# A change to a kernel

A Trainium2 kernel in raw Bass. Each change is traced through the code before it is run; then its result is given, and at the end why.

## The inputs

From the reference program:

~~~python
D_MODEL = 1024
BATCH = 1
SEQ = 256
DEPTH = 2
DEC_BATCH = 8
DEC_SEQ = 8
PAST_LEN = 2048
PAGE_SIZE = 128
N_MIXERS = 2
N_LAYERS_A = (DEPTH + 1) // 2
N_LAYERS_B = DEPTH // 2
A_HEADS = 8
A_KEY = 128
A_VAL = D_MODEL // A_HEADS
B_HEADS = 4
B_KEY = D_MODEL // 2 // B_HEADS
B_VAL = D_MODEL // B_HEADS
B_GATE_RANK = 16
B_GATE_NORMALIZER = 16.0
CHUNK = 16
MEM_LEN = 256
X_HEADS = 4
X_HEAD_DIM = D_MODEL // X_HEADS
N_EXPERTS = 16
N_GROUPS = 4
EXPERTS_PER_GROUP = N_EXPERTS // N_GROUPS
TOP_K = 2
D_EXPERT = 512
DN_ALPHA = (2 * DEPTH) ** 0.25
DN_BETA = (8 * DEPTH) ** -0.25
LN_EPS = 1e-5
RMS_EPS = 1e-6
A_IN = 2 * A_HEADS * A_KEY + A_HEADS * A_VAL + D_MODEL
B_IN = 2 * B_HEADS * B_KEY + B_HEADS * B_VAL + D_MODEL + B_GATE_RANK
kernel_name = "hgrn2_gla_memxattn_grouped_moe_step"
F32 = jnp.float32
_drawn_inputs = setup_inputs
def setup_inputs(seed: int = 0) -> dict:
    key = jax.random.key(seed)
    ks = iter(jax.random.split(key, 32))
    def nrm(shape, scale):
        return jax.random.normal(next(ks), shape, F32) * scale
    D = D_MODEL
    return {
        "x_prompt": nrm((BATCH, SEQ, D), 1.0),
        "x_sample": nrm((DEC_BATCH, DEC_SEQ, D), 1.0),
        "state_hgrn": nrm((N_LAYERS_A, DEC_BATCH, A_HEADS, A_KEY, A_VAL), 0.5),
        "state_gla": nrm((N_LAYERS_B, DEC_BATCH, B_HEADS, B_KEY, B_VAL), 1.0),
        "cache_mem_k": nrm((DEPTH, DEC_BATCH, MEM_LEN, X_HEADS, X_HEAD_DIM), 1.0),
        "cache_mem_v": nrm((DEPTH, DEC_BATCH, MEM_LEN, X_HEADS, X_HEAD_DIM), 1.0),
        "mem_prompt": nrm((BATCH, MEM_LEN, D), 1.0),
        "hgrn_w_in": nrm((N_LAYERS_A, D, A_IN), D ** -0.5),
        "hgrn_lb_logits": nrm((DEPTH + 1, A_HEADS * A_KEY), 0.1),
        "hgrn_norm_g": 1.0 + nrm((N_LAYERS_A, A_VAL), 0.02),
        "hgrn_w_out": nrm((N_LAYERS_A, A_HEADS * A_VAL, D), DN_BETA * (A_HEADS * A_VAL) ** -0.5),
        "gla_w_in": nrm((N_LAYERS_B, D, B_IN), D ** -0.5),
        "gla_w_gk2": nrm((N_LAYERS_B, B_GATE_RANK, B_HEADS * B_KEY), B_GATE_RANK ** -0.5),
        "gla_b_gk2": nrm((N_LAYERS_B, B_HEADS * B_KEY), 0.02),
        "gla_norm_g": 1.0 + nrm((N_LAYERS_B, B_VAL), 0.02),
        "gla_w_out": nrm((N_LAYERS_B, B_HEADS * B_VAL, D), DN_BETA * (B_HEADS * B_VAL) ** -0.5),
        "xattn_w_q": nrm((DEPTH, D, D), D ** -0.5),
        "xattn_w_kv": nrm((DEPTH, D, 2 * D), D ** -0.5),
        "xattn_w_o": nrm((DEPTH, D, D), DN_BETA * D ** -0.5),
        "router_w": nrm((D, N_EXPERTS), D ** -0.5),
        "router_bias": nrm((N_EXPERTS,), 0.01),
        "moe_w_gate": nrm((DEPTH, N_EXPERTS, D, D_EXPERT), D ** -0.5),
        "moe_w_up": nrm((DEPTH, N_EXPERTS, D, D_EXPERT), D ** -0.5),
        "moe_w_down": nrm((DEPTH, N_EXPERTS, D_EXPERT, D), DN_BETA * D_EXPERT ** -0.5),
        "ln_g": 1.0 + nrm((DEPTH, 3, D), 0.02),
        "ln_b": nrm((DEPTH, 3, D), 0.02),
    }
def setup_inputs(seed=0):
    import zlib
    import numpy as np
    out = dict(_drawn_inputs(seed))
    spreads = {}
    factors = {'hgrn_norm_g': 3.232, 'gla_b_gk2': 6.455, 'gla_norm_g': 8.0}
    for name, (base, spread) in spreads.items():
        noise = np.random.default_rng([zlib.crc32(name.encode()), seed]).standard_normal(out[name].shape)
        drawn = base * np.exp(spread * noise) if base else spread * noise
        out[name] = __import__('jax').numpy.asarray(drawn.astype(out[name].dtype))
    for name, factor in factors.items():
        out[name] = (out[name] * factor).astype(out[name].dtype)
    return out
~~~

## The kernel

This version passes the check below. Parts that the changes do not touch are left out, as marked.

~~~python
from contextlib import ExitStack
import concourse.bass as bass
from concourse import mybir
F32 = mybir.dt.float32
F32R = mybir.dt.float32r
I32 = mybir.dt.int32
U32 = mybir.dt.uint32
ACT = mybir.ActivationFunctionType
ALU = mybir.AluOpType
AX_X = mybir.AxisListType.X
P = 128
D = 1024
KT = D // P
# ... lines 14 to 17 left out
TILES = 3
# ... lines 19 to 29 left out
NB = 512
# ... lines 31 to 43 left out
MR, MH = 8, 4
# ... lines 45 to 111 left out
    return range(X_AFTER.index(db) * n, X_AFTER.index(db) * n + n) if db in X_AFTER else ()
def turn_bank(u, kt):
    return (2, 3, 6, 7)[kt % 4] if u else kt % 4
def live(t):
# ... lines 116 to 123 stand in the diff
    with ExitStack() as ctx:
        def sb(name, shape, dt=F32):
            return ctx.enter_context(nc.sbuf_tensor(name, shape, dt))
# ... lines 127 to 135 left out
        xt_hi = sb("xt_hi", [P, KT, TILES * P], F32R)
        xt_lo = sb("xt_lo", [P, KT, TILES * P], F32R)
        ln_gb = sb("ln_gb", [P, 2, D])
        ident = sb("ident", [P, P])
# ... lines 140 to 142 left out
        before = sb("before", [P, P])
# ... lines 144 to 171 left out
        ps = ctx.enter_context(nc.psum_tensor("ps", [P, 8, 512], F32))
# ... lines 173 to 180 left out
        for l in range(LAYERS):
            H, V, VB, _ = mixer_shape(l)
# ... lines 183 to 231 left out
        xt_ps, xt_h, xt_l, xt_pad = sem("xt_ps"), sem("xt_h"), sem("xt_l"), sem("xt_pad")
# ... lines 233 to 304 left out
        def _(sp):
            def load(k, groups, src, dst=None):
# ... lines 307 to 314 left out
                sp.dma_start(raw[:, slot_of(k)] if dst is None else dst, src).then_inc(loaded[slot_of(k)], 16)
# ... lines 316 to 323 left out
            def dense(first, last, groups):
                for k in range(first, last):
                    l = 0 if k < CHUNKS0 else 1
                    n = k - keys_no(l)
                    if 0 <= n < KV_CHUNKS:
                        kind, n = ("k", n) if n < BATCHES else ("v", n - BATCHES + NH)
                        load(k, groups, memory(l, kind, n), raw[:, slot_of(k)].rearrange("p (t u) c -> p t u c", u=2))
                        if (kind, n) == ("k", 3):
                            values(l, 0)
                        elif (kind, n) == ("k", BATCHES - 1):
                            values(l, 1)
                            values(l, 2)
                        elif (kind, n) == ("v", 4):
                            sp.wait_ge(at_sc, 4 * l + 3)
                            values(l, 5)
                    else:
                        k2 = k - l * KV_CHUNKS - (KV_CHUNKS if n >= KV_CHUNKS else 0)
                        w, col = block_source(k2 // 2)
                        load(k, groups, chunk_of(w, col, k2 % 2))
                        if n == KV_CHUNKS + 1:
                            sp.wait_ge(at_sc, 4 * l + 4)
                            for n in range(6, BATCHES):
                                values(l, n)
            def group(l, base, groups, g, first):
                order = [4, 5, 6, 7, 0, 1, 2, 3] + list(range(MR, GCH)) if first else range(GCH)
                for j in order:
# ... lines 350 to 359 left out
                    elif first and j < NR:
                        sp.wait_ge(w_used, at(base - NR + j + 1, groups, GCH))
                    else:
                        sp.wait_ge(w_used, at(base + j - MR + 1, groups, GCH))
# ... lines 364 to 376 left out
            for l in range(LAYERS):
                H, V, VB, _ = mixer_shape(l)
# ... lines 379 to 414 left out
            for t in range(TILES):
                sp.wait_ge(ln_done, TILES * (3 * LAYERS - 1) + t + 1)
                rows = a["y_prompt"][0, t * P:(t + 1) * P, :] if t < 2 else a["y_sample"].rearrange("b t c -> (b t) c")
                sp.dma_start(rows, x[0:live(t), t, :]).then_inc(y_out, 16)
# ... lines 419 to 424 left out
        def _(pool):
# ... lines 426 to 562 left out
            for l in range(LAYERS):
                H, V, VB, _ = mixer_shape(l)
# ... lines 565 to 591 left out
        def _(act):
            splits = [0]
            def split(k, groups):
# ... lines 595 to 605 left out
                nc.scalar.activation(hi_at(hi_slot(k)), raw_at(r), ACT.Copy).then_inc(w_high, 1)
            def split_expert(l, j, g, first):
                base = CHUNKS0 if l == 0 else CHUNKS1
                act.wait_ge(loaded[j % MR], at(16 * moe_loads_of(l, j), g, 16 * GCH // MR))
                act.wait_ge(w_used, at(base if first and j < MH else base + j - MH + 1, g, GCH))
                nc.scalar.activation(hi_at(j % MH), raw_at(j % MR), ACT.Copy).then_inc(w_high, 1)
            def split_next(n, g):
# ... lines 613 to 615 left out
                nc.scalar.activation(hi_at(hi_slot(k)), raw_at(slot_of(k)), ACT.Copy).then_inc(w_high, 1)
# ... lines 617 to 624 left out
            def transposed(u, hi, tiles, kts):
                for kt in kts:
                    act.wait_ge(xt_ps, 8 * u + kt + 1)
                    nc.scalar.activation(hi[:, kt, 0:tiles * P], ps[:, turn_bank(u, kt), 0:tiles * P], ACT.Copy).then_inc(xt_h, 1)
            def tile_rstd(q, t):
                act.wait_ge(ln_var, TILES * q + t + 1)
                rs = rstd[0:live(t), t:t + 1]
# ... lines 632 to 634 left out
            def tile_sums(l, t, added):
                n, q = live(t), 3 * l + 2
                act.wait_ge(mo[l]["read"], added)
                rows, aside = x[0:n, t, :], st_moe["h"][0:n].rearrange("p e f -> p (e f)")
                nc.scalar.activation(aside, rows, ACT.Copy, scale=-1.0 / D, accum_out=mean_var[0:n, t, 0:1]).then_inc(ln_mean, 1)
# ... lines 640 to 646 left out
            def turned(u, t):
                n = live(t)
                per = NB // n
# ... lines 650 to 656 stand in the diff
                    nc.scalar.activation(st_moe["xn_hi"][:, t, :], x[:, t, :], ACT.Copy).then_inc(mo[q // 3]["xh"], 1)
                tile_rstd(q, 0)
                tile_rstd(q, 1)
                if u:
                    turned(u, 0)
# ... lines 662 to 664 left out
                if u:
                    turned(u, 1)
                    turned(u, 2)
# ... lines 668 to 670 left out
            def gate_exps(l, c):
# ... lines 672 to 674 left out
                hs = slice(4 * c, 4 * c + 4)
# ... lines 676 to 682 left out
            def head_keys(l, h):
                m, n = st_mix[l], l * 8 + h
                act.wait_ge(hd_tr, n + 1)
                nc.scalar.activation(m["kt"][:, n % 2], ps[:, 2, 0:PROMPT], ACT.Copy).then_inc(hd_kt, 1)
                if h:
                    act.wait_ge(hd_km, n)
                nc.scalar.activation(high_low_keys(l)[0:96], ps[0:96, 2, PROMPT:2 * PROMPT].rearrange("p (f k) -> p f k", f=2), ACT.Copy).then_inc(hd_kh, 1)
            def head_rows(l, h):
                V, m, n = mixer_shape(l)[1], st_mix[l], l * 8 + h
                act.wait_ge(hd_in, n + 1)
                nc.scalar.activation(m["os"][:, 0], ps[:, 5, 0:2 * V], ACT.Copy).then_inc(hd_os, 1)
            def head_mid(l, h):
# ... lines 695 to 698 left out
                nc.scalar.activation(m["st"][:, n % 2, 0:V], ps[:, 3, 0:V], ACT.Copy).then_inc(hd_mid, 1)
# ... lines 700 to 707 left out
            def head_norm(l, h):
# ... lines 709 to 717 left out
                nc.scalar.activation(xt_hi[:, h * VB:(h + 1) * VB, 0:NT], m["y"][:], ACT.Copy).then_inc(hd_hi, 1)
            nc.scalar.preload_act_table_set("natural_log_exp_and_others")
            def memory_rows(t, half):
                act.wait_ge(xt_ps, 4 * t + 2 * half + 2)
                nc.scalar.activation(st_kv["mem_hi"][:, 4 * half:4 * half + 4, t * P:(t + 1) * P], ps[:, 4 + 2 * t + half, :].rearrange("p (k s) -> p k s", s=P),
                                     ACT.Copy).then_inc(xt_h, 2)
            def first_piece(kc):
                act.wait_ge(first_in[kc] if kc < 3 else loaded[slot_of(0)], 16)
                nc.scalar.activation(hi_at(hi_slot(0))[:, kc, :], raw_at(slot_of(0))[:, kc, :], ACT.Copy).then_inc(first_high if kc < 3 else w_high, 1)
# ... lines 727 to 735 left out
            for db in range(KV_BLOCKS):
# ... lines 737 to 739 left out
                block_out(db, None, st_kv["out"][:, par], ps[:, 4 * par:4 * par + 2, :], ACT.Copy).then_inc(evac[par], 1)
# ... lines 741 to 743 left out
            nc.scalar.activation(r_hi[:], router[:], ACT.Copy).then_inc(rt_w, 1)
# ... lines 745 to 747 left out
            for l in range(LAYERS):
# ... lines 749 to 753 left out
                def decay_args():
                    act.wait_ge(mx_lr, 1)
                    nc.scalar.activation(m["lr_t"], ps[0:16, 7, 0:NT], ACT.Copy).then_inc(mx_lrc, 1)
# ... lines 757 to 764 left out
                for nb in range(IN_BLOCKS[l]):
# ... lines 766 to 775 left out
                    elif kind == "v":
# ... lines 777 to 783 left out
                        nc.scalar.activation(m["v"][64:P, 2, c * NB:(c + 1) * NB], ps[0:64, 4 * par + 2, :], ACT.Copy).then_inc(v_high, 1)
# ... lines 785 to 815 left out
                for c in range(2):
# ... lines 817 to 819 left out
                    nc.scalar.activation(t_["qs"][:, 4 * c:4 * c + 4, :, 0:8], ps[:, b4:b4 + 4, PROMPT:NT].rearrange("p c (b i) -> p c b i", b=8),
                                         ACT.Copy).then_inc(evac[d2 % 2], 1)
                def keys_out(n):
                    for s in (0, 2):
# ... lines 824 to 826 left out
                        nc.scalar.activation(t_["kt"][:, n % KT_SLOTS, 2 * s:2 * s + 2, :], ps[:, key_bank(n, s), :].rearrange("p (b m) -> p b m", b=2),
                                             ACT.Copy).then_inc(at_ka, 1)
# ... lines 829 to 836 left out
                def prompt_pt(r):
                    act.wait_ge(at_pt, 8 * l + r + 1)
                    nc.scalar.activation(t_["pt"][:, r % 2, :, (r // 2) * P:(r // 2 + 1) * P],
                                         ps[:, (0, 1, 6, 7)[r], :].rearrange("p (h q) -> p h q", h=XH), ACT.Copy).then_inc(at_pta, 1)
                def samples_pt(r):
                    act.wait_ge(at_pt, 8 * l + 4 + 2 * r + 1)
                    nc.scalar.activation(t_["pts"][:, r, 0], ps[:, 6 - 2 * r, :].rearrange("p (h s) -> p h s", h=XH), ACT.Copy).then_inc(at_pta, 1)
                def rows_out(r):
# ... lines 845 to 848 left out
                    nc.scalar.activation(t_["rows"][:, r, 0:NB], ps[:, 6 - 2 * r, :], ACT.Copy).then_inc(at_ona, 1)
                def rows_back(r):
                    act.wait_ge(at_ot, 2 * l + r + 1)
                    nc.scalar.activation(xt_hi[:, :, PROMPT + 32 * r:PROMPT + 32 * r + 32].rearrange("p k (b i) -> p k b i", b=4),
                                         ps[:, 2 + 4 * r:4 + 4 * r, :].rearrange("p a (k b i) -> p (a k) b i", k=4, b=4)[:, :, :, 0:8],
                                         ACT.Copy).then_inc(at_oh, 1)
# ... lines 855 to 869 left out
                for c in range(2):
                    act.wait_ge(at_pv, 2 * l + c + 1)
                    nc.scalar.activation(xt_hi[:, 4 * c:4 * c + 4, 0:PROMPT], ps[:, 2 - 2 * c:4 - 2 * c, :].rearrange("p a (b q) -> p (a b) q", b=2),
                                         ACT.Copy).then_inc(at_oh, 1)
# ... lines 874 to 887 left out
                g0 = 0 if groups is None else groups
# ... lines 889 to 891 left out
                nc.scalar.activation(m["rt"][:], ps[0:EXPERTS, 4, 0:TILES * P], ACT.Copy).then_inc(rt_c, 1)
# ... lines 893 to 896 left out
                def side(i, what, n, k, bank_no=7):
# ... lines 898 to 900 left out
                    bank = ps[:, bank_no, :]
                    if what == "cw":
                        nc.scalar.activation(m["cw"][:], bank[:, 0:EPG], ACT.Copy).then_inc(s["read"], 1)
                    elif what == "pt":
                        nc.scalar.activation(m["pick_t"][:], bank[:, 0:TILES * P], ACT.Copy).then_inc(s["read"], 1)
                    elif what == "g":
                        nc.scalar.activation(m["xg"][:, n * NB:(n + 1) * NB], bank, ACT.Copy).then_inc(s["read"], 1)
                    else:
                        nc.scalar.activation(xt_hi[:, 4 * n:4 * n + 4, 0:P], bank.rearrange("p (k s) -> p k s", k=4), ACT.Copy).then_inc(s["xgh"], 1)
                def sums_out(g):
                    act.wait_ge(w_used, at(base, g, GCH))
                    nc.scalar.activation(m["y_hi"][:].rearrange("p (a c) -> p a c", a=2), ps[:, 4:6, :], ACT.Copy).then_inc(s["yh"], 1)
                def visit(i, first, last_one):
# ... lines 914 to 917 left out
                    for j in range(GCH):
                        for e in range(EPG):
                            if j == GU_LAST[e]:
                                act.wait_ge(w_used, at(base + j + 1, g, GCH))
                                act.wait_ge(s["h"], i * EPG + e + 1)
                                nc.scalar.activation(m["sil"][:], ps[:, 2 * (e % 2), :], ACT.Silu).then_inc(s["sil"], 1)
                        if j in T_AFTER:
                            e = T_AFTER[j]
                            act.wait_ge(s["t"], i * EPG + e + 1)
                            nc.scalar.activation(m["ht_hi"][:, e % 2], ps[:, 6, :].rearrange("p (k s) -> p k s", k=4), ACT.Copy).then_inc(s["hth"], 1)
# ... lines 928 to 930 left out
                        if first and 4 <= j < 4 + TILES:
                            act.wait_ge(s["xl"], TILES)
                            nc.scalar.activation(x[:, j - 4, :], x[:, j - 4, :], ACT.Copy, scale=ALPHA).then_inc(s["scaled"], 1)
# ... lines 934 to 939 left out
                base = CHUNKS0 if l == 0 else CHUNKS1
# ... lines 941 to 960 left out
        def _(dve):
# ... lines 962 to 966 left out
            def split(k, groups):
                dve.wait_ge(w_high, at(k + 1, groups, GCH))
                nc.vector.tensor_tensor(lo_at(slot_of(k)), raw_at(slot_of(k)), hi_at(hi_slot(k)).bitcast(F32), ALU.subtract).then_inc(w_low, 1)
            def split_expert(k, j, g):
                dve.wait_ge(w_high, at(k + 1, g, GCH))
                nc.vector.tensor_tensor(lo_at(j % MR), raw_at(j % MR), hi_at(j % MH).bitcast(F32), ALU.subtract).then_inc(w_low, 1)
            def split_next(n, g):
                k = CHUNKS0 + n
                dve.wait_ge(w_high, at(k + GCH + 1, g, GCH))
                nc.vector.tensor_tensor(lo_at(slot_of(k)), raw_at(slot_of(k)), hi_at(hi_slot(k)).bitcast(F32), ALU.subtract).then_inc(w_low, 1)
# ... lines 977 to 983 left out
            def transposed(u, hi, lo, tiles, kts):
                for kt in kts:
                    dve.wait_ge(xt_h, 8 * u + kt + 1)
                    nc.vector.tensor_tensor(lo[:, kt, 0:tiles * P], ps[:, turn_bank(u, kt), 0:tiles * P],
                                            hi[:, kt, 0:tiles * P].bitcast(F32), ALU.subtract).then_inc(xt_l, 1)
            def add_tile(db, t, c):
                n = live(t)
# ... lines 991 to 997 left out
            def samples_pad(src):
                nc.vector.tensor_copy(xt_hi[:, :, NT:TILES * P], src).then_inc(xt_pad, 1)
            def tile_stats(t, c):
                n = live(t)
# ... lines 1002 to 1013 left out
            def tile_norm(q, t):
                n = live(t)
# ... lines 1016 to 1019 left out
                link(nc.vector.scalar_tensor_tensor(out=xt, in0=xt, scalar=mean_var[0:n, t, 0:1], in1=ln_gb[0:n, 0, :],
                                                    op0=ALU.subtract, op1=ALU.mult))
# ... lines 1022 to 1024 left out
            def tile_scale(l, t):
                n, q = live(t), 3 * l + 2
# ... lines 1027 to 1036 left out
            def turned(u, t):
                n = live(t)
                per = NB // n
                for half in range(KT // per):
# ... lines 1041 to 1047 stand in the diff
                    if t < 2:
                        dve.wait_ge(ln_tile, 2 * (q - q // 3) + t + 1)
                    else:
                        dve.wait_ge(w_used, at(chunk_no(db) + 2, groups, GCH))
                    ins = add_tile(db, t, 1)
                    if t == 2:
                        ins.then_inc(evac[par], 1)
                        dve.wait_ge(evac[par], db // 2 + 1)
                    else:
# ... lines 1057 to 1066 stand in the diff
            nc.vector.memset(x[64:P, 2, :], 0.0).then_inc(x_pad, 1)
            def memory_rows(t, half):
                dve.wait_ge(xt_h, 4 * t + 2 * half + 2)
                hi = st_kv["mem_hi"][:, 4 * half:4 * half + 4, t * P:(t + 1) * P]
                nc.vector.tensor_tensor(st_kv["mem_lo"][:, 4 * half:4 * half + 4, t * P:(t + 1) * P], ps[:, 4 + 2 * t + half, :].rearrange("p (k s) -> p k s", s=P),
                                        hi.bitcast(F32), ALU.subtract).then_inc(xt_l, 2)
            def first_piece(kc):
                dve.wait_ge(first_high if kc < 3 else w_high, kc + 1 if kc < 3 else 1)
                nc.vector.tensor_tensor(lo_at(slot_of(0))[:, kc, :], raw_at(slot_of(0))[:, kc, :], hi_at(hi_slot(0))[:, kc, :].bitcast(F32), ALU.subtract).then_inc(first_low if kc < 3 else w_low, 1)
# ... lines 1076 to 1084 left out
            for db in range(KV_BLOCKS):
                split_ahead(db, None)
                transposed(1, xt_hi, xt_lo, TILES, x_rows(db))
                if db == 1:
# ... lines 1089 to 1094 left out
                    nc.vector.tensor_tensor(lb_rows[:], lb_rows[:], lb_tmp[:].unsqueeze(1).to_broadcast([P, 3, 8]), ALU.subtract).then_inc(consts, 1)
            dve.wait_ge(xt_l, 16)
            samples_pad(xt_lo[:, :, PROMPT:NT].bitcast(F32))
# ... lines 1098 to 1104 left out
            nc.vector.tensor_tensor(lr_lo[:], w_lr[:], lr_hi[:].bitcast(F32), ALU.subtract)
            nc.vector.tensor_tensor(r_lo[:], router[:], r_hi[:].bitcast(F32), ALU.subtract).then_inc(rt_w, 1)
            groups = None
            for l in range(LAYERS):
# ... lines 1109 to 1115 left out
                def gate_args(c):
                    hs = slice(4 * c, 4 * c + 4)
                    dve.wait_ge(mx_scan, 8 * l + 4 * c + 4)
                    for off, size, mid in ((0, CH, CH // 2), (PROMPT, 8, 4)):
                        end = PROMPT if off == 0 else NT
                        b, lo, hi = (x[:, hs, off:end].rearrange("p h (c i) -> p h c i", i=size) for x in (m["b"], m["e"][:, 0], m["e"][:, 3]))
                        shape = [P, 4, (end - off) // size, size]
                        nc.vector.tensor_tensor(lo, b, b[:, :, :, mid:mid + 1].to_broadcast(shape), ALU.subtract)
                        ins = nc.vector.tensor_tensor(hi, b[:, :, :, size - 1:size].to_broadcast(shape), b, ALU.subtract)
                    ins.then_inc(hd_t, 1)
                def key_products(c):
                    hs = slice(4 * c, 4 * c + 4)
# ... lines 1128 to 1130 left out
                def query_products(c):
                    hs = slice(4 * c, 4 * c + 4)
# ... lines 1133 to 1223 left out
                def head_keys_low(h):
# ... lines 1225 to 1227 left out
                    nc.vector.tensor_tensor(keys, ps[64:96, 2, PROMPT:2 * PROMPT].rearrange("p (f k) -> p f k", f=2), keys.bitcast(F32), ALU.subtract).then_inc(hd_kl, 1)
                def values_low():
# ... lines 1230 to 1232 left out
                    nc.vector.tensor_tensor(out[32:64, 1, :], v[96:P, 2, :], out[96:P, 0, :].bitcast(F32), ALU.subtract).then_inc(hd_vl, 1)
# ... lines 1234 to 1248 left out
                def head_out(h):
# ... lines 1250 to 1256 left out
                    nc.vector.tensor_tensor(xt_hi[:, rows, NT:TILES * P], m["y"][:, :, PROMPT:NT], xt_hi[:, rows, PROMPT:NT].bitcast(F32), ALU.subtract).then_inc(hd_fin, 1)
                def head_states(h, turns_of):
                    n = 8 * l + h
                    for f in turns_of:
                        dve.wait_ge(hd_us, us_done(l, h) + f + 1)
                        per = NB // V
# ... lines 1263 to 1300 left out
                        nc.vector.tensor_copy(t_["kt"][:, n % KT_SLOTS, 2 * s:2 * s + 2, :],
                                              ps[:, key_bank(n, s), :].rearrange("p (b m) -> p b m", b=2)).then_inc(at_kv, 1)
# ... lines 1303 to 1325 left out
                def rows_back(r):
                    dve.wait_ge(at_oh, 4 * l + 2 + r + 1)
                    cols = slice(PROMPT + 32 * r, PROMPT + 32 * r + 32)
                    bank = ps[:, 2 + 4 * r:4 + 4 * r, :].rearrange("p a (k b i) -> p (a k) b i", k=4, b=4)[:, :, :, 0:8]
                    high = xt_hi[:, :, cols].rearrange("p k (b i) -> p k b i", b=4).bitcast(F32)
                    nc.vector.tensor_tensor(xt_lo[:, :, cols].rearrange("p k (b i) -> p k b i", b=4), bank, high, ALU.subtract)
                    nc.vector.tensor_tensor(xt_hi[:, :, NT + 32 * r:NT + 32 * r + 32].rearrange("p k (b i) -> p k b i", b=4), bank, high, ALU.subtract).then_inc(at_ol, 1)
# ... lines 1333 to 1352 left out
                for c in range(2):
                    dve.wait_ge(at_oh, 4 * l + c + 1)
                    nc.vector.tensor_tensor(xt_lo[:, 4 * c:4 * c + 4, 0:PROMPT], ps[:, 2 - 2 * c:4 - 2 * c, :].rearrange("p a (b q) -> p (a b) q", b=2),
                                            xt_hi[:, 4 * c:4 * c + 4, 0:PROMPT].bitcast(F32), ALU.subtract).then_inc(at_ol, 1)
# ... lines 1357 to 1367 left out
                block_norm(db + 5, groups, 3 * l + 1, 3 + 3 * l)
                m, s = st_moe, mo[l]
                for t in range(TILES):
                    dve.wait_ge(s["xh"], t + 1)
# ... lines 1372 to 1378 stand in the diff
                link(V_.tensor_tensor(m["sel"][:], m["sc"][:], r_bias[:].unsqueeze(1).to_broadcast([P, TILES, EXPERTS]), ALU.add))
                sel = m["sel"][:].rearrange("p t (g e) -> p t g e", g=GROUPS)
                V_.tensor_tensor(m["pair"][:, :, :, 0:3], sel[:, :, :, 0:3], sel[:, :, :, 1:4], ALU.add)
                V_.tensor_tensor(m["pair"][:, :, :, 3:5], sel[:, :, :, 0:2], sel[:, :, :, 2:4], ALU.add)
# ... lines 1383 to 1423 left out
                def side(i, what, n, k, bank_no=7):
                    bank = ps[:, bank_no, :]
                    if what == "s":
                        dve.wait_ge(s["side"], k)
                        rows = live(n // 2)
                        cols = x[0:rows, n // 2, (n % 2) * NB:(n % 2 + 1) * NB]
                        V_.tensor_tensor(cols, cols, bank[0:rows], ALU.add).then_inc(s["read"], 1)
# ... lines 1431 to 1439 left out
                    elif what == "t":
                        dve.wait_ge(s["xgh"], 2 * i + n + 3)
                        V_.tensor_tensor(xt_lo[:, 4 * n:4 * n + 4, 0:P], bank.rearrange("p (k s) -> p k s", k=4),
                                         xt_hi[:, 4 * n:4 * n + 4, 0:P].bitcast(F32), ALU.subtract).then_inc(s["read"], 1)
                def sums_out(i):
                    dve.wait_ge(s["yh"], i)
                    V_.tensor_tensor(m["y_lo"][:].rearrange("p (a c) -> p a c", a=2), ps[:, 4:6, :],
                                     m["y_hi"][:].rearrange("p (a c) -> p a c", a=2).bitcast(F32), ALU.subtract).then_inc(s["yl"], 1)
                def visit(i, first, last_one):
                    g = i if groups is None else groups + i
# ... lines 1450 to 1452 left out
                    for j in range(GCH):
# ... lines 1454 to 1458 left out
                        if j in T_AFTER:
                            e = T_AFTER[j]
                            dve.wait_ge(s["hth"], i * EPG + e + 1)
                            V_.tensor_tensor(m["ht_lo"][:, e % 2], ps[:, 6, :].rearrange("p (k s) -> p k s", k=4),
                                             m["ht_hi"][:, e % 2].bitcast(F32), ALU.subtract).then_inc(s["htl"], 1)
                        for k, (jj, what, n) in enumerate(uses):
                            if max(jj, 0) == j and not (what == "pt" and last_one):
                                side(i, what, n, side_start(i) + k + 1)
                        if j + MH < GCH or not last_one:
# ... lines 1468 to 1473 stand in the diff
                link(V_.tensor_reduce(m["gm"][:], m["sel"][:], AX_X, ALU.max))
                first_of(m["r2"][:], m["sel"][:], m["gm"][:], e_rank[:], EXPERTS)
                link(V_.tensor_scalar(m["r1"][:], m["r2"][:], -2 * BIG, None, ALU.mult))
# ... lines 1477 to 1487 left out
                for j in range(2, MH):
                    split_expert(base + j, j, g0)
# ... lines 1490 to 1496 left out
                groups = nl + 1 if groups is None else groups + nl + 1
# ... lines 1498 to 1500 left out
                for t in range(TILES):
                    tile_scale(l, t)
                    if t == 1 and l == 0:
                        turned(4, 0)
# ... lines 1505 to 1511 stand in the diff
        def _(pe):
            mm = nc.tensor.matmul
            def three(out, hi_w, lo_w, hi_x, lo_x, start, stop, x_moves, shared=False):
# ... lines 1515 to 1519 left out
            def tile_products(par, r, rh, kc, kt, t):
                start, stop = kt == 0, kt == KT - 1
                if t == 2:
                    if kt:
                        mm(ps[0:64, 4 * par + 2, :], xt_hi[:, kt, PROMPT:NT], w_lo[:, r, kc, :], start=False, stop=False)
                    ins = mm(ps[:, 4 * par + 2, :], xt_hi[:, kt, PROMPT:TILES * P], w_hi[:, rh, kc, :], start=start, stop=stop)
                    if kt == 0:
                        ins = mm(ps[0:64, 4 * par + 2, :], xt_hi[:, kt, PROMPT:NT], w_lo[:, r, kc, :], start=False, stop=False)
# ... lines 1528 to 1534 stand in the diff
                for half in range(2):
                    k = chunk_no(db) + half
                    if k == 0:
                        pe.wait_ge(xt_l, 6)
                    else:
                        pe.wait_ge(w_low, at(k + 1, groups, GCH))
# ... lines 1541 to 1546 stand in the diff
                            pe.wait_ge(first_low if kc < 3 else w_low, kc + 1 if kc < 3 else 1)
                        start, stop = kt == 0, kt == KT - 1
                        if db < KV_BLOCKS:
                            for t in range(tiles):
                                toks = slice(t * P, (t + 1) * P)
                                ins = three(ps[:, 4 * par + t, :], w_hi[:, rh, kc, :], w_lo[:, r, kc, :],
                                            st_kv["mem_hi"][:, kt, toks], st_kv["mem_lo"][:, kt, toks], start, stop, False)
                        elif mode == "T":
                            for n in range(4):
                                cols = slice(n * P, (n + 1) * P)
                                ins = three(ps[:, 4 * par + n, 0:NT], w_hi[:, rh, kc, cols], w_lo[:, r, kc, cols],
                                            xt_hi[:, kt, 0:NT], xt_lo[:, kt, 0:NT], start, stop, True)
                        else:
                            for t in range(tiles):
                                ins = tile_products(par, r, rh, kc, kt, t)
                    ins.then_inc(w_used, 1)
# ... lines 1563 to 1596 left out
            def keep_busy(count, bank):
                pe.wait_ge(rt_w, 1)
                rows = r_hi[:].rearrange("p k e -> p (k e)")
                for n in range(count):
                    mm(ps[:, bank, :].rearrange("p (a c) -> p a c", a=4), rows, rows.unsqueeze(1).to_broadcast([P, 4, P]), start=True, stop=True)
            def turn(q, u, t):
                pe.wait_ge(ln_done, TILES * q + t + 1)
# ... lines 1604 to 1615 stand in the diff
                pe.wait_ge(evac[(db - 1) % 2], (db - 1) // 2 + 1)
                if q % 3 == 0:
                    keep_busy(9, 7)
# ... lines 1619 to 1625 stand in the diff
                    if kt >= 4:
                        pe.wait_ge(xt_l, 8 * u + kt - 3)
                    for t in range(tiles):
                        ins = nc.tensor.transpose(ps[:, turn_bank(u, kt), t * P:(t + 1) * P], src[:, t, kt * P:(kt + 1) * P], ident[:])
                    ins.then_inc(xt_ps, 1)
            def head_scores(l, h):
                m, n = st_mix[l], l * 8 + h
                e, lev, bank = m["e"], m["lev"][:, n % 2], n % 2
# ... lines 1634 to 1636 left out
                for t in range(2):
                    toks = slice(t * P, (t + 1) * P)
                    mm(ps[:, bank, t * P:(t + 1) * P], m["k"][:, h, toks], m["q"][:, h, toks], start=True, stop=True)
                for t in range(2):
                    toks = slice(t * P, (t + 1) * P)
                    mm(ps[:, bank, PROMPT + t * P:PROMPT + (t + 1) * P], e[:, 3, h, toks], e[:, 2, h, toks], start=True, stop=True)
                for b in range(4):
                    t, r = b // 2, 64 * (b % 2)
                    col = PROMPT + t * P + r + 32
                    mm(ps[r:r + 32, bank, col:col + 32], lev[:, 128 + 32 * b:160 + 32 * b], lev[:, 32 * b:32 * b + 32], start=True, stop=True)
                for t in range(2):
                    col = PROMPT + t * P + 64
                    mm(ps[0:64, bank, col:col + 64], lev[:, 384 + 64 * t:448 + 64 * t], lev[:, 256 + 64 * t:320 + 64 * t], start=True, stop=True)
                mm(ps[64:P, bank, PROMPT:PROMPT + 64], m["k"][:, h, PROMPT:NT], m["q"][:, h, PROMPT:NT], start=True, stop=True).then_inc(hd_sc, 1)
            def head_keys(l, h):
# ... lines 1652 to 1655 left out
                for t in range(2):
                    nc.tensor.transpose(ps[:, 2, t * P:(t + 1) * P], lev[:, 640 + t * P:640 + (t + 1) * P], ident[:])
                for f in range(2):
                    for c in range(3):
                        ins = mm(ps[32 * c:32 * c + 32, 2, PROMPT + f * P:PROMPT + (f + 1) * P],
                                 m["e"][:, 3, h, PROMPT + 32 * f:PROMPT + 32 * f + 32], ident[:], start=True, stop=True)
# ... lines 1662 to 1670 left out
            def head_inter(l, h):
# ... lines 1672 to 1677 left out
                for r in range(2):
                    toks = slice(PROMPT + 32 * r, PROMPT + 32 * r + 32)
# ... lines 1680 to 1682 left out
            def head_output(l, h):
                H, V, VB, _ = mixer_shape(l)
# ... lines 1685 to 1692 left out
                for vb in range(VB):
                    vc = slice(h * V + vb * P, h * V + (vb + 1) * P)
# ... lines 1695 to 1707 left out
            def head_samples(l, h, turns_of):
                V, VB, m, n = mixer_shape(l)[1], mixer_shape(l)[2], st_mix[l], l * 8 + h
                per = NB // V
# ... lines 1711 to 1724 left out
            def head_mean(l, h):
                H, V, VB, _ = mixer_shape(l)
# ... lines 1727 to 1737 left out
            for t in range(2):
                warm((2, 1)[t])
                pe.wait_ge(mem_in[t], 16)
                for kt in range(KT):
                    ins = nc.tensor.transpose(ps[:, 4 + 2 * t + kt // 4, (kt % 4) * P:(kt % 4 + 1) * P], st_kv["mem"][:, t, kt * P:(kt + 1) * P], ident[:])
# ... lines 1743 to 1745 left out
            for db in range(KV_BLOCKS):
                dense(db, None, "N", 2)
# ... lines 1748 to 1753 left out
            pe.wait_ge(xt_l, 16)
            groups = None
            for l in range(LAYERS):
                H, V, VB, _ = mixer_shape(l)
                m = st_mix[l]
                if l == 1:
# ... lines 1760 to 1766 left out
                    for kt in range(KT):
                        ins = three(ps[0:16, 7, 0:NT], lr_hi[:, kt, :], lr_lo[:, kt, :], xt_hi[:, kt, 0:NT], xt_lo[:, kt, 0:NT], kt == 0, kt == KT - 1, True)
# ... lines 1769 to 1782 left out
                for nb in range(2 * l, IN_BLOCKS[l]):
# ... lines 1784 to 1788 left out
                    dense(first_block(l) + nb, groups, "N" if kind == "v" else "T")
# ... lines 1790 to 1793 left out
                for h in range(H):
# ... lines 1795 to 1807 left out
                    if h == 0:
                        keep_busy(9 if l == 0 else 5, 4)
                    head_samples(l, h, (0, 1))
                half_tile(last, groups, 0, 1, (8 * l, VB))
                if l == 1:
                    head_samples(l, H - 1, (2, 3))
                half_tile(last, groups, 0, 2, (8 * l, VB))
                head_mean(l, H - 1)
# ... lines 1816 to 1822 stand in the diff
                def keys_in(n):
                    k = keys_no(l) + n
                    pe.wait_ge(loaded[slot_of(k)], at(16 * loads_of(k), groups, 16 * GCH // MR))
                    rows = raw[:, slot_of(k)].rearrange("p (t u) c -> p t (u c)", u=2)
                    for s in range(4):
# ... lines 1828 to 1831 left out
                        for b2 in range(2):
                            for mh in range(2):
                                ins = nc.tensor.transpose(ps[:, key_bank(n, s), b2 * MEM + mh * P:b2 * MEM + (mh + 1) * P],
                                                          rows[:, mh, (2 * s + b2) * P:(2 * s + b2 + 1) * P], ident[:])
# ... lines 1836 to 1866 left out
                def prob_transposes(t, banks):
                    for mh in range(2):
                        for hh in range(XH):
                            ins = nc.tensor.transpose(ps[:, banks[mh], hh * P:(hh + 1) * P], t_["p"][:, t, hh, mh * P:(mh + 1) * P], ident[:])
# ... lines 1871 to 1892 left out
                def samples_rows(r):
# ... lines 1894 to 1897 left out
                    for b8 in range(8):
                        ins = nc.tensor.transpose(ps[:, 2 + 4 * r + b8 // 4, (b8 % 4) * P:(b8 % 4 + 1) * P], t_["rows"][:, r, b8 * P:(b8 + 1) * P], ident[:])
# ... lines 1900 to 1934 left out
                out_half(0, 2)
                for t in range(TILES):
                    out_half(1, t)
# ... lines 1938 to 1943 stand in the diff
                m, s = st_moe, mo[l]
                pe.wait_ge(rt_c, l + 1)
                for t in range(TILES):
                    ins = nc.tensor.transpose(ps[:, 5, t * EXPERTS:(t + 1) * EXPERTS], m["rt"][:, t * P:(t + 1) * P], ident[0:EXPERTS, 0:EXPERTS])
                ins.then_inc(rt_ps, 1)
                m, s = st_moe, mo[l]
                keep_busy(12, 6)
# ... lines 1951 to 1957 left out
                keep_busy(15, 6)
                base = CHUNKS0 if l == 0 else CHUNKS1
                def side(i, what, n, k, bank_no=7):
# ... lines 1961 to 1968 left out
                    elif what == "s":
                        cols = slice((n % 2) * NB, (n % 2 + 1) * NB)
# ... lines 1971 to 1974 left out
                    elif what == "pt":
                        for t in range(TILES):
                            ins = nc.tensor.transpose(ps[:, 7, t * P:(t + 1) * P], m["pick"][:, t, :].bitcast(F32), ident[:])
# ... lines 1978 to 1983 left out
                    else:
                        for kc in range(4):
                            ins = nc.tensor.transpose(ps[:, bank_no, kc * P:(kc + 1) * P], m["xg"][:, n * NB + kc:(n + 1) * NB:4], ident[:])
                    ins.then_inc(s["side"], 1)
                def visit(i, first, last_one):
                    g = i if groups is None else groups + i
# ... lines 1990 to 1992 left out
                    for j, (what, e, half) in enumerate(MOE_ORDER):
                        hi, lo = hi_at(j % MH), lo_at(j % MR)
# ... lines 1995 to 2004 left out
                        pe.wait_ge(w_low, at(base + j + 1, g, GCH))
                        for kc in range(4):
                            if what == "down":
                                ht = 2 * half + kc // 2
                                ins = three(ps[:, 4 + kc % 2, :], hi[:, kc, :], lo[:, kc, :], m["ht_hi"][:, e % 2, ht, :],
                                            m["ht_lo"][:, e % 2, ht, :], e == 0 and ht == 0, e == EPG - 1 and ht == 3, False)
                            else:
                                kt = 4 * half + kc
                                ins = three(ps[:, 2 * (e % 2) + (what == "up"), :], hi[:, kc, :], lo[:, kc, :], xt_hi[:, kt, 0:P],
                                            xt_lo[:, kt, 0:P], kt == 0, kt == KT - 1, False)
                        ins.then_inc(w_used, 1)
                        if j in T_AFTER:
# ... lines 2017 to 2020 left out
                            for kc in range(4):
                                ins = nc.tensor.transpose(ps[:, 6, kc * P:(kc + 1) * P], m["h"][:, e2 % 2, (kc // 2) * 256 + kc % 2:(kc // 2 + 1) * 256:2], ident[:])
# ... lines 2023 to 2027 left out
                for k, (what, n, bank) in enumerate((("g", 0, 7), ("g", 1, 6), ("t", 0, 2), ("t", 1, 3))):
                    side(-1, what, n, SKIPPED + k + 1, bank)
# ... lines 2030 to 2035 left out
                keep_busy(9, 0)
                for n in range(6):
                    side(nl + 1, "s", n, nl * 12 + 13 + n, (7, 6, 0, 1, 2, 3)[n])
                groups = nl + 1 if groups is None else groups + nl + 1
                if l == 0:
                    db = first_block(1)
                    def turn_next(t):
                        pe.wait_ge(ln_done, TILES * 2 + t + 1)
# ... lines 2044 to 2056 stand in the diff
                    keep_busy(14, 4)
                    turn_next(0)
                    pe.wait_ge(s["read"], (groups - 1) * 12 + 18)
                    pe.wait_ge(evac[0], db // 2)
                    keep_busy(7, 2)
# ... lines 2062 to 2092 left out
~~~

## The check

Each version is built for the chip and then run in the instruction-level simulator with its race detector on. The run must end, and the outputs must be finite and agree with the reference within bounds. A version can fail by a data race, a semaphore race, a deadlock, NaN or inf, wrong values, a read of memory that it has not written, or a refusal by the build. The simulator fills memory that was never written with NaN and refuses most reads of bytes that still belong to an earlier tile.

## Change 1, to the kernel above

~~~diff
--- before.py
+++ after.py
@@ -116,8 +116,12 @@
     return P if t < 2 else NT - 2 * P
 def turns(u, t):
     return 16 + 5 * (u - 2) + 2 * t
-def turn_bank0(u, t):
-    return (4, 6, 3)[t] if u == 4 else (0, 2, 7)[t]
+def lows(u, n):
+    return 16 + 6 * (u - 2) - (u > 4) + n
+def norm_bank(u, t, half):
+    if u in (2, 5):
+        return ((0, 4), (2, 5), (7,))[t][half]
+    return ((4, 6, 3)[t] if u == 4 else (0, 2, 7)[t]) + half
 def at(static, groups, per):
     return static if groups is None else groups * per + static
 def decoder_step(nc, a):
@@ -650,7 +654,7 @@
                 for half in range(KT // per):
                     act.wait_ge(xt_ps, turns(u, t) + half + 1)
                     nc.scalar.activation(xt_hi[:, per * half:per * (half + 1), t * P:t * P + n],
-                                         ps[:, turn_bank0(u, t) + half, :].rearrange("p (k s) -> p k s", s=n), ACT.Copy).then_inc(xt_h, 1)
+                                         ps[:, norm_bank(u, t, half), :].rearrange("p (k s) -> p k s", s=n), ACT.Copy).then_inc(xt_h, 1)
             def layer_norm(q, u, moe=False):
                 def rows_hi(t):
                     act.wait_ge(ln_done, TILES * q + t + 1)
@@ -1041,7 +1045,15 @@
                     dve.wait_ge(xt_h, turns(u, t) + half + 1)
                     hi = xt_hi[:, per * half:per * (half + 1), t * P:t * P + n]
                     nc.vector.tensor_tensor(xt_lo[:, per * half:per * (half + 1), t * P:t * P + n],
-                                            ps[:, turn_bank0(u, t) + half, :].rearrange("p (k s) -> p k s", s=n), hi.bitcast(F32), ALU.subtract).then_inc(xt_l, 1)
+                                            ps[:, norm_bank(u, t, half), :].rearrange("p (k s) -> p k s", s=n), hi.bitcast(F32), ALU.subtract).then_inc(xt_l, 1)
+            def turned_half(u, t, half):
+                n = live(t)
+                kts = slice(4 * half, 4 * half + 4)
+                bank, kt0 = (half, 0) if t < 2 else (0, 4 * half)
+                dve.wait_ge(xt_h, turns(u, t) + bank + 1)
+                nc.vector.tensor_tensor(xt_lo[:, kts, t * P:t * P + n],
+                                        ps[:, norm_bank(u, t, bank), kt0 * n:(kt0 + 4) * n].rearrange("p (k s) -> p k s", s=n),
+                                        xt_hi[:, kts, t * P:t * P + n].bitcast(F32), ALU.subtract).then_inc(xt_l, 1)
             def block_norm(db, groups, q, u):
                 par = db % 2
                 for t in range(TILES):
@@ -1057,10 +1069,9 @@
                         link(ins)
                     link(tile_stats(t, 1))
                     tile_norm(q, t)
-                    if t == 1:
-                        turned(u, 0)
-                turned(u, 1)
-                turned(u, 2)
+                for half in range(2):
+                    for t in range(TILES):
+                        turned_half(u, t, half)
             def inverse(t):
                 link(nc.vector.tensor_scalar(t, t, 1.0, None, ALU.add))
                 link(nc.vector.reciprocal(t, t))
@@ -1372,7 +1383,6 @@
                     nc.vector.tensor_tensor(m["xn_lo"][:, t, :], x[:, t, :], m["xn_hi"][:, t, :].bitcast(F32), ALU.subtract).then_inc(s["xl"], 1)
                 base = CHUNKS0 if l == 0 else CHUNKS1
                 g0 = 0 if groups is None else groups
-                split_expert(base, 0, g0)
                 dve.wait_ge(rt_e, l + 1)
                 inverse(m["sc"][:])
                 V_ = nc.vector
@@ -1468,6 +1478,7 @@
                             split_expert(base + j + MH, j + MH, g)
                         elif l == 0 and j + MH - GCH < NH:
                             split_next(j + MH - GCH, g)
+                split_expert(base, 0, g0)
                 split_expert(base + 1, 1, g0)
                 for n in range(2):
                     side(-1, "t", n, SKIPPED + 3 + n, 2 + n)
@@ -1505,7 +1516,7 @@
                 if l == 0:
                     turned(4, 1)
                     turned(4, 2)
-                    dve.wait_ge(xt_l, turns(4, 2) + 1)
+                    dve.wait_ge(xt_l, lows(4, 5))
                     samples_pad(xt_lo[:, :, PROMPT:NT].bitcast(F32))
                     splits[0] += NH
         @block.tensor
@@ -1528,7 +1539,7 @@
                     return ins
                 toks = slice(t * P, (t + 1) * P)
                 return three(ps[:, 4 * par + t, :], w_hi[:, rh, kc, :], w_lo[:, r, kc, :], xt_hi[:, kt, toks], xt_lo[:, kt, toks], start, stop, False)
-            def dense(db, groups, mode, tiles=TILES):
+            def dense(db, groups, mode, tiles=TILES, u=None):
                 par = db % 2
                 if db >= 2:
                     pe.wait_ge(evac[par], db // 2)
@@ -1541,6 +1552,8 @@
                     if k == 1:
                         pe.wait_ge(xt_l, 8)
                     r, rh = slot_of(k), hi_slot(k)
+                    if half and u is not None:
+                        pe.wait_ge(xt_l, lows(u, 6))
                     for kc in range(4):
                         kt = 4 * half + kc
                         if k == 0:
@@ -1604,12 +1617,12 @@
                 n = live(t)
                 per = NB // n
                 for kt in range(KT):
-                    ins = nc.tensor.transpose(ps[:, (0, 2, 7)[t] + kt // per, (kt % per) * n:(kt % per + 1) * n], x[0:n, t, kt * P:(kt + 1) * P], ident[0:n, 0:n])
+                    ins = nc.tensor.transpose(ps[:, norm_bank(u, t, kt // per), (kt % per) * n:(kt % per + 1) * n], x[0:n, t, kt * P:(kt + 1) * P], ident[0:n, 0:n])
                     if kt % per == per - 1:
                         ins.then_inc(xt_ps, 1)
                 if t == 2:
-                    keep_busy(5, 5 if q % 3 < 2 else 4)
-                    pe.wait_ge(xt_l, turns(u, t) + 1)
+                    keep_busy(5, 6 if q % 3 == 0 else 5)
+                    pe.wait_ge(xt_l, lows(u, 3))
             def block_norm(db, groups, q, u):
                 tile_block(db, groups, 0)
                 tile_block(db, groups, 1)
@@ -1619,7 +1632,7 @@
                 turn(q, u, 0)
                 tile_block(db, groups, 2)
                 turn(q, u, 1)
-                keep_busy(18 if q % 3 == 0 else 20, 7)
+                keep_busy(13 if q % 3 == 0 else 15, 7)
                 turn(q, u, 2)
             def transpose_in(u, src, tiles, kts):
                 for kt in kts:
@@ -1816,7 +1829,7 @@
                 db = last
                 second_half(db, groups, (8 * l, VB))
                 block_norm(db + 1, groups, 3 * l, 2 + 3 * l)
-                dense(db + 2, groups, "T")
+                dense(db + 2, groups, "T", u=2 + 3 * l)
                 dense(db + 3, groups, "T")
                 pe.wait_ge(evac[db % 2], db // 2 + 2)
                 t_ = st_att
@@ -1938,6 +1951,8 @@
                 block_norm(db + 5, groups, 3 * l + 1, 3 + 3 * l)
                 pe.wait_ge(rt_w, 2)
                 for kt in range(KT):
+                    if kt == 4:
+                        pe.wait_ge(xt_l, lows(3 + 3 * l, 6))
                     ins = three(ps[0:EXPERTS, 4, 0:TILES * P], r_hi[:, kt, :], r_lo[:, kt, :], xt_hi[:, kt, :], xt_lo[:, kt, :],
                                 kt == 0, kt == KT - 1, True)
                 ins.then_inc(rt_ps, 1)
@@ -2044,13 +2059,13 @@
                         n = live(t)
                         per = NB // n
                         for kt in range(KT):
-                            ins = nc.tensor.transpose(ps[:, turn_bank0(4, t) + kt // per, (kt % per) * n:(kt % per + 1) * n], x[0:n, t, kt * P:(kt + 1) * P], ident[0:n, 0:n])
+                            ins = nc.tensor.transpose(ps[:, norm_bank(4, t, kt // per), (kt % per) * n:(kt % per + 1) * n], x[0:n, t, kt * P:(kt + 1) * P], ident[0:n, 0:n])
                             if kt % per == per - 1:
                                 ins.then_inc(xt_ps, 1)
                     def first_values(t, half):
                         k = chunk_no(db) + half
                         pe.wait_ge(w_low, at(k + 1, groups, GCH))
-                        pe.wait_ge(xt_l, turns(4, t) + half + 1 if t < 2 else turns(4, t) + 1)
+                        pe.wait_ge(xt_l, lows(4, 2 * t + half + 1 if t < 2 else 5))
                         for kc in range(4):
                             ins = tile_products(0, slot_of(k), hi_slot(k), kc, 4 * half + kc, t)
                         return ins
~~~

### Trace

1. Hunks in order.
   - `turn_bank0` goes. `lows(u, n)` (a count for xt_l) and `norm_bank(u, t, half)` (PSUM bank) come in.
   - ACT `turned`: bank name only. DVE `turned`: the same.
   - New DVE `turned_half(u, t, half)`: writes xt_lo, reads PSUM and xt_hi, increments xt_l.
   - DVE `block_norm`: the three `turned` calls give way to six `turned_half` calls after all three tiles.
   - `split_expert(base, 0, g0)` moves from before `rt_e` to just before `split_expert(base + 1, 1, g0)`.
   - The DVE wait before `samples_pad` becomes `lows(4, 5)`.
   - PE `dense` gains `u` and a wait for `lows(u, 6)` at half 1.
   - PE `turn`: new banks, `keep_busy(5, 6 or 5)`, final wait `lows(u, 3)`. `keep_busy` counts 18/20 become 13/15.
   - `dense(db + 2, ..., u=2 + 3 * l)`; the router loop waits for `lows(3 + 3 * l, 6)` at kt 4; `turn_next` and `first_values` are renamed and recounted.

2. xt_l arithmetic. Before the first norm xt_l is 16. The norms run in the order u = 2, 3, 4, 5, 6. u = 2, 3, 5 and 6 go through `block_norm`, now 6 increments each. u = 4 still uses `turned`: 2 + 2 + 1 = 5. The true bases are 16, 22, 28, 33, 39. `lows` gives 16, 22, 28, 16+18-1 = 33 and 16+24-1 = 39. All match. xt_ps and xt_h keep 5 per norm, so `turns` (16, 21, 26, 31, 36) still suits the ACT and DVE waits on them.

3. u = 4 uses. `first_values` for t 0, 1 waits for 28 + 2t + half + 1, which are increments 1 to 4, and for t 2 waits for 28 + 5 = 33. `samples_pad` waits for 33, exactly after `turned(4, 2)` on the same DVE queue. The old 31 would have been too small now, and it is replaced. Closed.

4. `turned_half` operands. For t < 2, n is 128: `bank = half`, kt0 = 0, columns 0:512, four blocks of 128, against xt_lo kts 4*half..4*half+3. For t = 2, n is 64: bank index 0, kt0 = 0 or 4, columns 0:256 or 256:512 of bank 7, four blocks of 64. PE places kt at `(kt % 8) * 64`, so kt 4 begins at 256. Shapes and data agree. `norm_bank(u, 2, 0)` indexes `(7,)[0]` legally, and `kt // 8` is 0. One PSUM input and one SBUF input on DVE is the same form as before.

5. Does each `turned_half` wait long enough? t 0: turns + 1 or + 2. t 1: turns(u,1) + 1 or + 2. t 2: turns(u,2) + 1 both times. ACT issues the five copies in that order in `layer_norm`, so each value names the right bank. The third `turned_half` has waited for all five, so PE's pass of `lows(u, 3)` also orders all of xt_hi.

6. Banks for u = 2 and 5: (0,4), (2,5), 7. Which parity does the block have? `turn(q, u, 1)` already wrote bank 2 before tile 2 was necessarily added. With parity 0 the tile-2 product would sit in bank 2, so the block has parity 1 and its products are in banks 4, 5, 6.
   - `turn(q, u, 0)` writes bank 4 after ln_done for tile 0. That follows `add_tile(db, 0, 1)`, the reader of bank 4.
   - `turn(q, u, 1)` writes bank 5 after ln_done for tile 1, which follows the read of bank 5.
   - `tile_block(db, groups, 2)` lies between them and uses bank 6 only.
   - Banks 0 and 2 held the preceding block, and PE waits for `evac[(db - 1) % 2]` before turning.
   No reader remains on any of them.

7. `keep_busy(5, 6)` after `turn(..., 2)` for q % 3 == 0. Bank 6 held tile 2; ln_done for tile 2 follows its add. Bank 5 would have clashed with half 1 of tile 1, but it is no longer used there. For u = 3 and 6 the bank is 5, while the turns occupy 0, 1, 2, 3, 7; block db+5 also has parity 1, and bank 5 was tile 1's, already added. Both are free.

8. PE leaves `turn` after only three of six low parts. What does it overwrite early? `dense(db + 2, "T")` has parity 0 and writes banks 0 to 3. At base + 3, DVE has read bank 0 (t 0, half 0), bank 2 (t 1, half 0) and the first half of 7. Banks 4, 5 and the rest of 7 are still being read, and dense stays in 0 to 3. For u = 3 and 6, where half 1 is in banks 1 and 3, the next PE work is the router, written to bank 4. Its kt 4 wait for base + 6 precedes any later PE write. So the split bank map is needed only for u = 2 and 5, and it is applied there.

9. Operands of those matmuls. Half 0 reads kt 0 to 3 of xt_hi and xt_lo columns 0:NT; base + 3 covers the three tiles' kts 0:4. Half 1 waits for base + 6 before kt 4. `dense(db + 3)` writes banks 4 to 7, after that same wait in PE order, so DVE's reads of 4, 5 and 7 are over. The router reads all 384 columns; the pad columns are not written by these turns in either version.

10. Overwriting xt_lo too soon? The tile products of `block_norm` for tiles 0 and 1 read xt_lo columns of their own tile; those for tile 2 read none. `turned_half` for tile t follows xt_h, hence xt_ps, from transposes issued after `tile_block` t. The Trainium skill's TensorE page states that matmuls complete in program order, so those reads are over. The new calls for tile 0 come later than the old ones.

11. Deadlock in `block_norm`? DVE no longer waits for xt_h between tiles 1 and 2. PE's `turn` 0 waits for ln_done only; ACT's `turned` waits for xt_ps; DVE's tile 2 waits for w_used of `tile_block` 2. Then turn 2, ACT copies, six low parts, and PE proceeds. PE's base + 6 waits need only DVE work in this same block. No cycle.

12. The moved `split_expert`. w_low order stays base, then base + 1. ACT's first four splits wait for `w_used` at(base) and loads, neither of which needs this w_low. PE's printed w_low wait for base + 1 is in `visit`, after the router work. Raw slot 0 and hi slot 0 are reloaded only behind later w_used counts, so they still hold chunk base. lo slot 0 is free because w_high >= base + 1 implies w_used >= base. The PE lines between router and first sides are partly left out; nothing printed waits there for w_low.

13. Names: the printed uses of `turn_bank0` are all replaced, and PE's literal tuple too. Left-out lines are taken as not using it.

14. Weighing. The riskiest new access is dense(db + 2) writing banks 0 to 3 while DVE still reads half 1. `((0, 4), (2, 5), (7,))` with the `lows(u, 3)` and `lows(u, 6)` waits closes it. Counts, banks and order all hold, so the forecast is that the version passes.

Verdict before the run: it passes the check (chance of passing: 88 in 100).

### Result

The version passed the check. It also gave the right result on a Trainium2 chip.

## Why change 1 passed

A near version failed with a data race:

~~~text
PsumBankConflict: PSUM bank conflict (core 0): PE WRITE(ps) and the earlier DVE READ(ps) both use PSUM bank 1, partitions 0-31, and nothing orders them: the earlier instruction is DVE instruction #291 and engine PE is only synchronized with DVE instructions through #290.
Prior Instruction I-4006 : DVE TensorTensor wait:S[xt_h]>=18 out=[dt.float32r@xt_lo_set+1536:[[3072, 128], [384, 4], [1, 128]]] in=[dt.float32@ps_set+512:[[4096, 128], [1, 512]], dt.float32@xt_hi_set+1536:[[3072, 128], [384, 4], [1, 128]]] op=AluOpType.subtract  update:S[xt_l]++1
[cut]
~~~

From that version to this one (the hunks that bear on the fault; 2 others are left out):

~~~diff
--- before.py
+++ after.py
@@ -119,6 +119,8 @@
 def lows(u, n):
     return 16 + 6 * (u - 2) - (u > 4) + n
-def turn_bank0(u, t):
-    return (4, 6, 3)[t] if u == 4 else (0, 2, 7)[t]
+def norm_bank(u, t, half):
+    if u in (2, 5):
+        return ((0, 4), (2, 5), (7,))[t][half]
+    return ((4, 6, 3)[t] if u == 4 else (0, 2, 7)[t]) + half
 def at(static, groups, per):
     return static if groups is None else groups * per + static
@@ -653,5 +655,5 @@
                     act.wait_ge(xt_ps, turns(u, t) + half + 1)
                     nc.scalar.activation(xt_hi[:, per * half:per * (half + 1), t * P:t * P + n],
-                                         ps[:, turn_bank0(u, t) + half, :].rearrange("p (k s) -> p k s", s=n), ACT.Copy).then_inc(xt_h, 1)
+                                         ps[:, norm_bank(u, t, half), :].rearrange("p (k s) -> p k s", s=n), ACT.Copy).then_inc(xt_h, 1)
             def layer_norm(q, u, moe=False):
                 def rows_hi(t):
@@ -1051,5 +1053,5 @@
                 dve.wait_ge(xt_h, turns(u, t) + bank + 1)
                 nc.vector.tensor_tensor(xt_lo[:, kts, t * P:t * P + n],
-                                        ps[:, turn_bank0(u, t) + bank, kt0 * n:(kt0 + 4) * n].rearrange("p (k s) -> p k s", s=n),
+                                        ps[:, norm_bank(u, t, bank), kt0 * n:(kt0 + 4) * n].rearrange("p (k s) -> p k s", s=n),
                                         xt_hi[:, kts, t * P:t * P + n].bitcast(F32), ALU.subtract).then_inc(xt_l, 1)
             def block_norm(db, groups, q, u):
@@ -1616,9 +1618,9 @@
                 per = NB // n
                 for kt in range(KT):
-                    ins = nc.tensor.transpose(ps[:, (0, 2, 7)[t] + kt // per, (kt % per) * n:(kt % per + 1) * n], x[0:n, t, kt * P:(kt + 1) * P], ident[0:n, 0:n])
+                    ins = nc.tensor.transpose(ps[:, norm_bank(u, t, kt // per), (kt % per) * n:(kt % per + 1) * n], x[0:n, t, kt * P:(kt + 1) * P], ident[0:n, 0:n])
                     if kt % per == per - 1:
                         ins.then_inc(xt_ps, 1)
                 if t == 2:
-                    keep_busy(5, 5 if q % 3 < 2 else 4)
+                    keep_busy(5, 6 if q % 3 == 0 else 5)
                     pe.wait_ge(xt_l, lows(u, 3))
             def block_norm(db, groups, q, u):
~~~

The easiest place to break is the early release in `turn`: PE goes on at `pe.wait_ge(xt_l, lows(u, 3))`, when DVE has read only the three first halves. For u = 2 and 5 the next matmuls are `dense(db + 2, groups, "T", u=2 + 3 * l)`, whose half 0 writes banks 0 to 3. `return ((0, 4), (2, 5), (7,))[t][half]` keeps the unread halves in banks 4, 5 and 7. The wait for `lows(u, 6)` stands before half 1, and so before `dense(db + 3, ...)` reaches banks 4 to 7.

The near version had the same wait, but tile 0's second half lay in bank 1. Its message shows the DVE subtract with `wait:S[xt_h]>=18`, which is turns(2, 0) + 2. It reads `ps_set+512`, bank 1, and writes `xt_lo_set+1536`, kt 4 on: `turned_half(2, 0, 1)`, the fourth low part. PE was synchronized only through #290, the third. The PE write is likely the first bank-1 matmul of that `dense`; the message does not name it.

The rule comes from the message and the PSUM page: two engines on one bank and quadrant must be ordered. Since bank 5 now holds tile 1's second half, `keep_busy` moves to bank 6 there. For u = 3 and 6 the next bank is the router's bank 4.

The trace in hindsight. The forecast was right. Step 8 decided it: it listed what DVE has read at base + 3 and compared that with banks 0 to 3; step 9 added the second half and the following `dense`. Step 7 caught that `keep_busy` had to leave bank 5. Step 6 inferred parity 1 from the bank map, and its evacuation of the preceding block rests partly on left-out lines. Step 12 rested on left-out PE and load lines, and step 13 on left-out uses of the old name. The pass settles these doubts for the simulated run, and the chip run gave the right result.

To carry over. When a wait is lowered so that PE proceeds after part of DVE's PSUM reads, list the banks still unread at the new count and check every PE write, filler matmuls included, up to the next full wait.
